# A change to a kernel

A Trainium2 kernel in Tile. Each change is traced through the code before it is run; then its result is given, and at the end why.

## The inputs

From the reference program:

~~~python
D_MODEL = 2048
BATCH = 1
SEQ = 256
DEPTH = 2
DEC_BATCH = 8
DEC_SEQ = 4
PAST_LEN = 2048
PAGE_SIZE = 128
N_MIXERS = 2
N_CONV_LAYERS = (DEPTH + 1) // 2
N_SSM_LAYERS = DEPTH // 2
N_META = 16
D_CONV = D_MODEL
CONV_WIDTH = 3
SSM_GROUP_WIDTH = 16
SSM_GROUPS = D_MODEL // SSM_GROUP_WIDTH
SSM_STATE = 64
D_FF = 4 * D_MODEL
NORM_EPS = 1e-6
kernel_name = "hybrid_shortconv_s5_decoder_step"
~~~

The reference program's inputs, by name, type and shape:

~~~text
x_prompt: float32 [1, 256, 2048]
x_sample: float32 [8, 4, 2048]
state_conv: float32 [1, 8, 2, 2048]
state_ssm_re: float32 [1, 8, 128, 64]
state_ssm_im: float32 [1, 8, 128, 64]
meta_tokens: float32 [16, 2048]
norm_mixer: float32 [2, 2048]
norm_mlp: float32 [2, 2048]
norm_final: float32 [2048]
conv_w_in: float32 [1, 2048, 6144]
conv_w: float32 [1, 3, 2048]
conv_w_out: float32 [1, 2048, 2048]
ssm_lambda_re: float32 [1, 128, 64]
ssm_lambda_im: float32 [1, 128, 64]
ssm_log_step: float32 [1, 128]
ssm_b_re: float32 [1, 128, 64, 16]
ssm_b_im: float32 [1, 128, 64, 16]
ssm_c_re: float32 [1, 128, 16, 64]
ssm_c_im: float32 [1, 128, 16, 64]
ssm_d: float32 [1, 2048]
ssm_glu_w_a: float32 [1, 2048, 2048]
ssm_glu_w_b: float32 [1, 2048, 2048]
mlp_w_up: float32 [2, 2048, 8192]
mlp_w_down: float32 [2, 8192, 2048]
~~~

## The kernel

This version passes the check below. Parts that the changes do not touch are left out, as marked.

~~~python
import math
from contextlib import ExitStack
import concourse.bass as bass
import concourse.tile as tile
from concourse import mybir
from concourse.masks import make_identity
F32 = mybir.dt.float32
F32R = mybir.dt.float32r
I32 = mybir.dt.int32
AF = mybir.ActivationFunctionType
ALU = mybir.AluOpType
PSUM = bass.MemoryType.PSUM
DRAM = bass.MemoryType.DRAM
P = 128
D = 2048
DFF = 8192
NT = D // P
NK = 76
NP = 68
NS = 8
NM = 4
NL = NK - NM
N0 = 4 * NK
N1 = 4 * NL
EPS = 1e-6
LOOK = 2
NRAW = 4
PARTS = (6, 10)
NPHASE1 = 4
BGOFF = 8
ULAG = 2
WP = 5
RATE = (2, 0, 0, 2, 3, 3)
class WeightStream:
    def __init__(self, nc, pool, slots):
        self.nc, self.pool, self.slots = nc, pool, slots
        self.raw, self.split = {}, {}
        self.idx = 0
        self.ndma = 0
        self.nprep = 0
        self.limit = len(slots)
    def dma_to(self, n):
        while self.ndma < min(n, self.limit):
            r = self.pool.tile([P, 2, 512], F32, tag="raw", name="raw", bufs=NRAW)
            self.nc.sync.dma_start(out=r, in_=self.slots[self.ndma][0])
            self.raw[self.ndma] = r
            self.ndma += 1
    def prep_to(self, n):
        while self.nprep < min(n, self.limit):
            i = self.nprep
            self.dma_to(i + 1)
            r = self.raw.pop(i)
            hi = self.pool.tile([P, 2, 512], F32R, tag="whi", name="whi", bufs=3)
            lo = self.pool.tile([P, 2, 512], F32R, tag="wlo", name="wlo", bufs=3)
            self.nc.scalar.activation(out=hi, in_=r, func=AF.Copy)
            eng = self.nc.gpsimd if self.slots[i][1] == "pool" else self.nc.vector
            eng.tensor_tensor(out=lo, in0=r, in1=hi.bitcast(F32), op=ALU.subtract)
            self.split[i] = (hi, lo)
            self.nprep += 1
    def take(self):
        i = self.idx
        self.prep_to(i + LOOK + 1)
        self.dma_to(i + LOOK + 1 + NRAW)
        self.idx += 1
        return self.split.pop(i)
def build(ctx, tc, I, O, dbg=None):
    nc = tc.nc
    V, S, G, T = nc.vector, nc.scalar, nc.gpsimd, nc.tensor
    cp = ctx.enter_context(tc.tile_pool(name="cp", bufs=1))
    wp = ctx.enter_context(tc.tile_pool(name="wp", bufs=1))
    rp = ctx.enter_context(tc.tile_pool(name="rp", bufs=1))
    tp = ctx.enter_context(tc.tile_pool(name="tp", bufs=2))
    pp = ctx.enter_context(tc.tile_pool(name="pp", bufs=1, space=PSUM))
    dp = ctx.enter_context(tc.tile_pool(name="dp", bufs=1, space=DRAM))
    ctx.enter_context(tc.manual_schedule())
    def psum():
        return pp.tile([P, 512], F32, tag="ps", name="ps", bufs=7)
    def psum1():
        return pp.tile([P, 512], F32, tag="px", name="px", bufs=1)
    slots = []
    def wslot(w, k0, c0, eng="dve"):
        slots.append((w[k0 * P:(k0 + 2) * P, c0:c0 + 512].rearrange("(t p) c -> p t c", p=P), eng))
    def wgroup(w, kts, c0, eng="dve"):
        for k0 in range(kts[0], kts[-1] + 1, 2):
            wslot(w, k0, c0, eng)
    KALL = list(range(NT))
    K1 = list(range(PARTS[0]))
    K2 = list(range(PARTS[0], NT))
    def wmlp(l):
        up, down = I["mlp_w_up"][l], I["mlp_w_down"][l]
        for f in range(9):
            if f < 8:
                for mg in range(2):
                    wgroup(up, KALL, f * 1024 + mg * 512)
            if f > 0:
                for mg in range(4):
                    wgroup(down, list(range((f - 1) * 8, f * 8)), mg * 512)
    w_in = I["conv_w_in"][0]
    for mg in range(4):
        for off in (D, 2 * D, 0):
            wgroup(w_in, KALL, off + mg * 512)
    for mg in range(4):
        wgroup(I["conv_w_out"][0], KALL, mg * 512)
    wmlp(0)
    end0 = len(slots)
    glu = [(n, mg) for mg in range(4) for n in ("ssm_glu_w_b", "ssm_glu_w_a")]
    for n, mg in glu[:NPHASE1]:
        wgroup(I[n][0], K1, mg * 512, "pool")
    for n, mg in glu[:NPHASE1]:
        first = n == glu[0][0] and mg == 0
        wgroup(I[n][0], K2[:6], mg * 512, "pool" if first else "dve")
        wgroup(I[n][0], K2[6:], mg * 512)
    for n, mg in glu[NPHASE1:]:
        wgroup(I[n][0], KALL, mg * 512)
    wmlp(1)
    W = WeightStream(nc, wp, slots)
    tasks = []
    bg = []
    heavy = [True]
    def later(fn, delay=1, front=False):
        if front:
            i = 0
            while i < len(tasks) and tasks[i][2]:
                i += 1
            tasks.insert(i, (W.idx + delay, fn, True))
        else:
            tasks.append((W.idx + delay, fn, False))
    pend = []
    def run_pend():
        p = pend[:]
        pend.clear()
        for f in reversed(p):
            f()
    def pop_tasks(n):
        run_pend()
        if tasks and tasks[0][2] and tasks[0][0] <= W.idx:
            tasks.pop(0)[1]()
            if heavy[0]:
                return
        k = 0
        i = 0
        while i < len(tasks) and k < n:
            if not tasks[i][2] and tasks[i][0] <= W.idx:
                tasks.pop(i)[1]()
                k += 1
            else:
                i += 1
    def flush():
        while tasks or pend:
            run_pend()
            if tasks:
                tasks.pop(0)[1]()
    def group(kts, rhs, n, rate=1, fast=False):
        ps = [psum() for _ in range(4)]
        def mm(m, kk, si, hi, lo):
            xh, xl = rhs(kts[si + kk])
            o = ps[m][:, :n]
            wh, wl = hi[:, kk, m * P:(m + 1) * P], lo[:, kk, m * P:(m + 1) * P]
            T.matmul(out=o, lhsT=wh, rhs=xh, start=si == 0 and kk == 0, stop=False)
            T.matmul(out=o, lhsT=wh, rhs=xl, start=False, stop=False)
            T.matmul(out=o, lhsT=wl, rhs=xh, start=False, stop=si + 2 >= len(kts) and kk == 1)
        for si in range(0, len(kts), 2):
            while si == 0 and len(tasks) > 3 and tasks[3][2]:
                tasks.pop(0)[1]()
            run_pend()
            hi, lo = W.take()
            if si + 2 >= len(kts):
                order = [(m, kk) for m in range(4) for kk in range(2)]
            else:
                order = [(m, kk) for kk in range(2) for m in range(4 if si else 3)]
                if si == 0:
                    order += [(3, 0), (3, 1)]
            for m, kk in order[:4]:
                mm(m, kk, si, hi, lo)
            pop_tasks(rate)
            for m, kk in order[4:]:
                mm(m, kk, si, hi, lo)
            if len(tasks) > 5 or fast:
                pop_tasks(rate)
            else:
                run_pend()
            if bg:
                f = bg[0]
                if hasattr(f, "__next__"):
                    if next(f, bg) is bg:
                        bg.pop(0)
                else:
                    bg.pop(0)
                    if f is not None:
                        it = f()
                        if hasattr(it, "__next__"):
                            bg.insert(0, it)
        return ps
    ident = cp.tile([P, P], F32, name="ident")
    ones = cp.tile([P, P], F32, name="ones")
    pv = cp.tile([P, P], F32, name="pv")
    a4 = cp.tile([P, 4, 64], F32, name="a4")
    h = cp.tile([P, NT, N0], F32, name="h")
    acc = cp.tile([P, N0], F32, name="acc")
    rstd = cp.tile([P, N0], F32, name="rstd")
    rstd2 = cp.tile([P, N0], F32, name="rstd2")
    one1 = cp.tile([P, 1], F32, name="one1")
    MIX, MLP, FIN, CONV = 0, 32, 64, 80
    def pcol(base, t):
        return pv[:, base + t:base + t + 1]
# ... lines 206 to 209 left out
    def warm_pe(n):
        ps = psum1()
        for _ in range(n):
            T.matmul(out=ps[:, :P], lhsT=ones, rhs=ones, start=True, stop=True)
    warm_pe(4)
    wc = tp.tile([P, 1], F32, tag="warm", name="wc")
    S.activation(out=wc, in_=one1, func=AF.Sqrt)
    xin = rp.tile([P, 2 * 8 * N0], F32, tag="HID", name="xin", bufs=2)
    xin2 = rp.tile([P, 2 * 8 * N0], F32, tag="HID", name="xin2", bufs=2)
    xc = [xin[:, 0:4096].rearrange("p (j c) -> p j c", j=4), xin2[:, 0:4096].rearrange("p (j c) -> p j c", j=4)]
    big = rp.tile([P, 12000], F32, tag="BIG", name="big")
    vyr = rp.tile([P, 2112], F32, tag="VYR", name="vyr")
# ... lines 222 to 228 left out
    def load_xp(c, n):
        nc.sync.dma_start(out=xc[c // 1024][NM:NP, :, c % 1024:c % 1024 + n], in_=xpr[:, :, c:c + n])
    load_xp(0, 256)
    S.dma_start(out=xc[0][0:NM, :, 0:256], in_=meta[:, :, 0:256])
    S.dma_start(out=xc[0][NP:NK, :, 0:256], in_=xsm[:, :, 0:256])
# ... lines 234 to 245 left out
        G.dma_start(out=xc[hf][0:NM, :, c0:], in_=meta[:, :, cs])
        G.dma_start(out=xc[hf][NP:NK, :, c0:], in_=xsm[:, :, cs])
    G.dma_start(out=prow2[0:32], in_=I["norm_mlp"].rearrange("l (t p) -> (l t) p", p=P))
    G.dma_start(out=prow2[32:48], in_=I["norm_final"].rearrange("(t p) -> t p", p=P))
    G.dma_start(out=prow2[48:96], in_=I["conv_w"][0].rearrange("w (t p) -> (w t) p", p=P))
    scv = big[:16, 4096:4096 + D]
    for b in range(2):
        G.dma_start(out=scv[b * NS:(b + 1) * NS, :], in_=I["state_conv"][0][:, b, :])
    def cols(ap, n):
        v = ap.rearrange("p (j k) -> p j k", j=4)
        return v[:, :, v.shape[2] - n // 4:]
    def square_acc(t, n, eng=None, first=None, tag="sq", late=False):
        hv, av = cols(h[:, t, :], n), cols(acc[:, :n], n)
        if t == 0 if first is None else first:
            S.activation(out=av, in_=hv, func=AF.Square)
            return
        if eng is None:
            sq = tp.tile([P, N0], F32, tag=tag, name="sq")
        else:
            sq = big[:, 7000 + t * N0:7000 + (t + 1) * N0]
        S.activation(out=cols(sq[:, :n], n), in_=hv, func=AF.Square)
        def add():
            (eng if eng is not None and t < 10 else V).tensor_tensor(out=acc[:, :n], in0=acc[:, :n], in1=sq[:, :n], op=ALU.add)
        if late:
            pend.append(lambda: pend.append(add))
        elif eng is None:
            pend.append(add)
        else:
            add()
    def scale_hi(x, t, n, base):
        S.activation(out=cols(x[:, 0, t, :n], n), in_=cols(h[:, t, :], n), func=AF.Copy, scale=pcol(base, t))
    def scale_lo(x, t, n, base):
        V.scalar_tensor_tensor(out=cols(x[:, 1, t, :n], n), in0=cols(h[:, t, :], n), scalar=pcol(base, t),
                               in1=cols(x[:, 0, t, :n], n).bitcast(F32), op0=ALU.mult, op1=ALU.subtract)
    def norm_tile(x, t, n, base, eng=None):
        square_acc(t, n, eng)
        scale_hi(x, t, n, base)
        pend.append(lambda: scale_lo(x, t, n, base))
    def rsqrt_from(ps, s, y, out, then=None):
        V.tensor_scalar(out=s, in0=ps, scalar1=1.0 / D, scalar2=EPS, op0=ALU.mult, op1=ALU.add)
        S.activation(out=out, in_=s, func=AF.Sqrt)
        def rest():
            V.reciprocal(out=y, in_=out)
            V.tensor_tensor(out=out, in0=y, in1=y, op=ALU.mult)
            V.scalar_tensor_tensor(out=out, in0=out, scalar=-0.5, in1=s, op0=ALU.mult, op1=ALU.mult)
            V.scalar_tensor_tensor(out=out, in0=out, scalar=1.5, in1=y, op0=ALU.add, op1=ALU.mult)
            if then is not None:
                then()
        pend.append(rest)
    def make_rstd(n, then=None):
        ps = psum1()
        T.matmul(out=ps[:, :n], lhsT=ones, rhs=acc[:, :n], start=True, stop=True)
        s = tp.tile([P, N0], F32, tag="sq", name="ns")
        y = tp.tile([P, N0], F32, tag="sq", name="ny")
        rsqrt_from(ps[:, :n], s[:, :n], y[:, :n], rstd[:, :n], then)
    xs = rp.tile([P, 2, NT, N0], F32R, tag="XS", name="xs")
    def params():
        ps = psum1()
        T.transpose(out=ps[:, :32], in_=prow[:32], identity=ident[:32, :32])
        V.tensor_copy(out=pv[:, :32], in_=ps[:, :32])
    def params2():
        ps = psum1()
        T.transpose(out=ps[:, :96], in_=prow2[:96], identity=ident[:96, :96])
        pend.append(lambda: V.tensor_copy(out=pv[:, 32:], in_=ps[:, :96]))
    def load_x(t, ps):
        for j in range(4):
            T.transpose(out=ps[:, j * NK:(j + 1) * NK],
                        in_=xc[t // 8][:NK, j, (t % 8) * P:(t % 8 + 1) * P], identity=ident[:NK, :NK])
        return ps
    def load_cp(t, ps):
        V.tensor_copy(out=h[:, t, :], in_=ps[:, :N0])
        scale_hi(xs, t, N0, MIX)
    def load_tile(t):
        ps = load_x(t, psum1())
        def cp():
            load_cp(t, ps)
            pend.append(lambda: scale_lo(xs, t, N0, MIX))
        pend.append(cp)
# ... lines 324 to 337 left out
    load_cp(4, p8[4])
    def lo_of(*ts):
        pend.append(lambda: [scale_lo(xs, t, N0, MIX) for t in ts])
    def squares(t, n):
        for u in range(t, t + n):
            square_acc(u, N0, G, False)
# ... lines 344 to 349 left out
    def load_past():
        ps = psum1()
        for t in range(NT):
            T.transpose(out=ps[:, t * 16:(t + 1) * 16], in_=scv[:, t * P:(t + 1) * P], identity=ident[:16, :16])
        pend.append(lambda: V.tensor_copy(out=past, in_=ps[:, :256].rearrange("p (t r) -> p t r", t=NT)))
    def rstd_conv():
        make_rstd(N0, lambda: V.tensor_tensor(out=rstd2, in0=rstd, in1=rstd, op=ALU.mult))
    d_b = dp.tile([2, 64, P, 16], F32, name="d_b")
    d_c = dp.tile([2, 64, P, 4, 16], F32, name="d_c")
    d_m1 = dp.tile([NT, 2, 64, 4, 2, 64], F32, name="d_m1")
    d_m2 = dp.tile([NT, 2, 64, 4, 2, 64], F32, name="d_m2")
    d_u = dp.tile([D, N0], F32, name="d_u")
    d_t = dp.tile([4, 16, P, 4, 16], F32, name="d_t")
    def prep_tasks():
        L = []
        st = {}
        LOG2E = 1.4426950408889634
        LN2H, LN2L = 0.693359375, -2.12194440e-4
        MAGIC = 12582912.0
        TWO_PI_A, TWO_PI_B = 6.28125, 1.9340515136718750e-3
        TWO_PI_C = 2 * math.pi - TWO_PI_A - TWO_PI_B
        EXPC = [1.0 / math.factorial(k) for k in range(9)]
        def nat(i, n=64):
            return st["vy"][:, i * 64:i * 64 + n]
        def t_alloc():
            st["vy"] = rp.tile([P, 2112], F32, tag="VYR", name="nat")
            st["big"] = rp.tile([P, 12000], F32, tag="BIG", name="prep")
            bg_ = st["big"]
            G.dma_start(out=nat(0), in_=I["ssm_lambda_re"][0])
            G.dma_start(out=nat(1), in_=I["ssm_lambda_im"][0])
            G.dma_start(out=nat(2, 1), in_=I["ssm_log_step"].rearrange("o g -> g o"))
            G.dma_start(out=nat(30, 16), in_=I["ssm_d"][0].rearrange("(g c) -> g c", c=16))
            G.dma_start(out=nat(31, 16), in_=I["norm_mixer"][1].rearrange("(g c) -> g c", c=16))
            G.dma_start(out=bg_[:, 0:1024], in_=I["ssm_b_re"][0].rearrange("g p c -> g (p c)"))
            G.dma_start(out=bg_[:, 1024:2048], in_=I["ssm_b_im"][0].rearrange("g p c -> g (p c)"))
# ... lines 385 to 401 left out
        def t_exp():
            yield from vexp(nat(2, 1), nat(3, 1), nat(4, 1), nat(5, 1), nat(6, 1))
            yield
            V.tensor_scalar(out=nat(7), in0=nat(0), scalar1=nat(3, 1), scalar2=None, op0=ALU.mult)
            yield from vexp(nat(7), nat(24), nat(4), nat(5), nat(6))
# ... lines 407 to 421 left out
        def cmul(o, a, b):
            t = nat(4)
            G.tensor_tensor(out=nat(o), in0=nat(a), in1=nat(b), op=ALU.mult)
            G.tensor_tensor(out=t, in0=nat(a + 1), in1=nat(b + 1), op=ALU.mult)
            G.tensor_tensor(out=nat(o), in0=nat(o), in1=t, op=ALU.subtract)
            G.tensor_tensor(out=nat(o + 1), in0=nat(a), in1=nat(b + 1), op=ALU.mult)
            G.tensor_tensor(out=t, in0=nat(a + 1), in1=nat(b), op=ALU.mult)
            G.tensor_tensor(out=nat(o + 1), in0=nat(o + 1), in1=t, op=ALU.add)
# ... lines 430 to 449 left out
        def t_wnorm():
            for o, n in ((st["big"][:, 0:2048], 128), (nat(30, 16), 1)):
                v = o.rearrange("g (p c) -> g p c", c=16)
                G.tensor_tensor(out=v, in0=v, in1=nat(31, 16).unsqueeze(1).to_broadcast([P, n, 16]), op=ALU.mult)
        def t_pow():
            cmul(10, 8, 8)
            cmul(12, 10, 8)
            cmul(14, 10, 10)
            for n in range(1, 4):
                cmul(16 + 2 * n, 14 + 2 * n, 8)
# ... lines 460 to 475 left out
        def t_w(ri, tau):
            bg_ = st["big"]
            b = [bg_[:, x * 1024:(x + 1) * 1024].rearrange("g (p c) -> g p c", c=16) for x in range(2)]
            tmp = bg_[:, 2048:3072].rearrange("g (p c) -> g p c", c=16)
            wb = bg_[:, 3072:7168].rearrange("g (p t c) -> g p t c", t=4, c=16)
            e = [nat(16 + 2 * tau + x).unsqueeze(2).to_broadcast([P, 64, 16]) for x in range(2)]
            o = wb[:, :, tau, :]
            G.tensor_tensor(out=o, in0=b[ri], in1=e[0], op=ALU.mult)
            G.tensor_tensor(out=tmp, in0=b[1 - ri], in1=e[1], op=ALU.mult)
            G.tensor_tensor(out=o, in0=o, in1=tmp, op=ALU.subtract if ri == 0 else ALU.add)
        def t_wm(ri, tau):
            bg_ = st["big"]
            wb = bg_[:, 3072:7168].rearrange("g (p t c) -> g p t c", t=4, c=16)
            mb = bg_[:, 7168:11264].rearrange("g (j c p) -> g j c p", j=4, c=16)
            S.activation(out=mb[:, 3 - tau], in_=wb[:, :, tau, :].rearrange("g p c -> g c p"), func=AF.Copy)
        def t_wout(ri):
            bg_ = st["big"]
            G.dma_start(out=d_b[ri].rearrange("p g c -> g p c"),
                        in_=bg_[:, 3072:7168].rearrange("g (p t c) -> g p t c", t=4, c=16)[:, :, 0, :])
        def t_m1out(ri, a):
            for g in (2 * a, 2 * a + 1):
                G.dma_start(out=d_m1[:, g % 2, :, g // 2, ri, :],
                            in_=st["big"][g::8, 7168:11264].rearrange("t (x p) -> t x p", p=64))
# ... lines 499 to 508 left out
        def t_cload():
            bg_ = st["big"] = rp.tile([P, 12000], F32, tag="BIG", name="prep2")
            G.dma_start(out=bg_[:, 0:1024], in_=I["ssm_c_re"][0].rearrange("g c p -> g (c p)"))
            G.dma_start(out=bg_[:, 1024:2048], in_=I["ssm_c_im"][0].rearrange("g c p -> g (c p)"))
        def t_cneg():
            bg_ = st["big"]
            G.tensor_scalar(out=bg_[:, 1024:2048], in0=bg_[:, 1024:2048], scalar1=-1.0, scalar2=None, op0=ALU.mult)
        L.extend([t_cload, None, None, None, t_cneg])
        def cbuf(ri, hf):
            off = 4096 + ((ri * 2 + hf) % 2) * 2560
            return st["big"][:, off:off + 2560].rearrange("g (p i c) -> g p i c", p=32, i=5)
# ... lines 520 to 532 left out
        def t_m2out(ri, hf, a):
            cb = cbuf(ri, hf)
            ps_ = slice(hf * 32, hf * 32 + 32)
            if a == 0:
                G.dma_start(out=d_c[ri].rearrange("p g t c -> g p (t c)")[:, ps_, :],
                            in_=cb[:, :, 0:4, :].rearrange("g p t c -> g p (t c)"))
            for g in (2 * a, 2 * a + 1):
                G.dma_start(out=d_m2[:, g % 2, ps_, g // 2, ri, :],
                            in_=cb[g::8, :, 1:5, :].rearrange("t p i c -> t p (i c)"))
# ... lines 542 to 549 left out
        def t_kalloc():
            st["big"] = rp.tile([P, 12000], F32, tag="BIG", name="prep3")
            G.memset(st["big"][:, 2560:6656], 0.0)
            G.dma_start(out=d_t.rearrange("j c (a g) i e -> (j c a) (g i e)", a=2), in_=st["big"][:, 2560:6656])
        def kld(c):
            off = (c % 2) * 1280
            b = st["big"]
            return (b[:, off:off + 256].rearrange("r (g c) -> r g c", g=16),
                    b[:, off + 256:off + 1280].rearrange("r (g x) -> r g x", g=16))
        def t_kload(c):
            wl, cl = kld(c)
            gs = slice(c * 16, c * 16 + 16)
            G.dma_start(out=wl, in_=d_b.rearrange("r p g c -> (r p) g c")[:, gs, :])
            G.dma_start(out=cl, in_=d_c.rearrange("r p g t c -> (r p) g (t c)")[:, gs, :])
        def ks():
            return st["big"][:16, 2560:2560 + 8192].rearrange("r (g t e) -> r g t e", t=4, e=16)
        def t_kmm(c, part):
            wl, cl = kld(c)
            ps = psum1()
            for g in range(part * 8, part * 8 + 8):
                T.matmul(out=ps[:16, g % 8 * 64:(g % 8 + 1) * 64], lhsT=wl[:, g, :], rhs=cl[:, g, :],
                         start=True, stop=True)
            g0 = c * 16 + part * 8
            pend.append(lambda: S.activation(out=ks()[:, g0:g0 + 8].rearrange("r g t e -> r (g t e)"), in_=ps[:16, :512],
                                             func=AF.Copy))
        def t_d():
            tmp = st["big"][:16, 0:2048].rearrange("r (g e) -> r g e", e=16)
            G.tensor_tensor(out=tmp, in0=ident[:16, :16].unsqueeze(1).to_broadcast([16, P, 16]),
                            in1=nat(28, P)[:16].unsqueeze(2).to_broadcast([16, P, 16]), op=ALU.mult)
            G.tensor_tensor(out=ks()[:, :, 0, :], in0=ks()[:, :, 0, :], in1=tmp, op=ALU.add)
        def t_tout(j):
            G.dma_start(out=d_t[j, :, :, j:4, :].rearrange("c g i e -> c g (i e)"),
                        in_=ks()[:, :, 0:4 - j, :].rearrange("c g t e -> c g (t e)"))
# ... lines 583 to 598 left out
    def rhs_of(x):
        return lambda kt: (x[:, 0, kt, :], x[:, 1, kt, :])
    def rhs_hid(b):
        return lambda kt: (b[kt // 8][:, 0, kt % 8, :], b[kt // 8][:, 1, kt % 8, :])
    def split(src, dh, dl):
        S.activation(out=dh, in_=src, func=AF.Copy)
        pend.append(lambda: V.tensor_tensor(out=dl, in0=src, in1=dh.bitcast(F32), op=ALU.subtract))
    def ev_c(t, i, ps):
        if t < 4:
            S.activation(out=ct[i], in_=ps[:, :N0], func=AF.Copy)
        else:
            V.tensor_tensor(out=ct[i], in0=ps[:, :N0], in1=rstd2, op=ALU.mult)
    def ev_h(t, i, ps):
        v = vx[i]
        vn = v[:, 2:6, :].rearrange("p b k -> p (b k)")
        V.tensor_tensor(out=vn, in0=ps[:, :N0], in1=ct[i], op=ALU.mult)
        if t < 4:
            V.tensor_tensor(out=vn, in0=vn, in1=rstd2, op=ALU.mult)
        G.tensor_copy(out=v[:, 0:2, 1:NP], in_=v[:, 4:6, 0:NP - 1])
        G.memset(v[:, 0:2, 0:1], 0.0)
        G.tensor_copy(out=v[:, 0:2, NP:NK], in_=past[:, t, :].rearrange("p (b s) -> p b s", b=2))
        G.tensor_copy(out=ncv[:, t, :].rearrange("p (b k) -> p b k", b=2), in_=v[:, 4:6, NP - 1:NK])
    def taps(t, i):
        v = vx[i].rearrange("p b k -> p (b k)")
        c = ct[i]
        S.activation(out=c, in_=v[:, 0:N0], func=AF.Copy, scale=pcol(CONV, t))
        def rest():
            for w in (1, 2):
                V.scalar_tensor_tensor(out=c, in0=v[:, w * NK:w * NK + N0], scalar=pcol(CONV + 16 * w, t), in1=c,
                                       op0=ALU.mult, op1=ALU.add)
            V.tensor_tensor(out=c, in0=c, in1=rstd, op=ALU.mult)
        pend.append(rest)
    def ev_b(t, i, ps):
        c1 = tp.tile([P, N0], F32, tag="ea", name="c1")
        V.tensor_tensor(out=c1, in0=ps[:, :N0], in1=ct[i], op=ALU.mult)
        zt = z[t // 8]
        split(c1, zt[:, 0, t % 8, :], zt[:, 1, t % 8, :])
    for mg in range(4):
        for part in range(3):
# ... lines 638 to 640 left out
            if mg % 2 == 0 and part == 2:
                z[mg // 2] = rp.tile([P, 2, 8, N0], F32R, tag="HID", name="z", bufs=2)
# ... lines 643 to 654 left out
    def h_add(t, ps, n):
        hv = cols(h[:, t, :], n)
        V.tensor_tensor(out=hv, in0=hv, in1=cols(ps[:, :n], n), op=ALU.add)
    cvt = [None]
    def conv_state_out(c):
        if c == 0:
            cvt[0] = rp.tile([P, 2112], F32, tag="VYR", name="cvt")
        cv = cvt[0]
        ps = psum1()
        for t in range(4):
            T.transpose(out=ps[:18, t * P:(t + 1) * P], in_=ncv[:, c * 4 + t, :], identity=ident)
        def ev():
            S.activation(out=cv[:18, c * 512:(c + 1) * 512], in_=ps[:18, :512], func=AF.Copy)
            if c == 3:
                for b in range(2):
                    G.dma_start(out=O[2][0, 0, b:b + 1, :], in_=cv[b * 9:b * 9 + 1, :D])
                    G.dma_start(out=O[5][0, :, b, :], in_=cv[b * 9 + 1:b * 9 + 9, :D])
        pend.append(ev)
    xs_mlp = rp.tile([P, 2, NT, N0], F32R, tag="XS", name="xs_m0")
    def ev_out(x, t, ps, n, base):
        h_add(t, ps, n)
        norm_tile(x, t, n, base)
    for mg in range(4):
        ps = group(KALL, rhs_hid(z), N0)
# ... lines 679 to 687 left out
    def ev_up(hb, i, ps, n):
        zt = tp.tile([P, N0], F32, tag="ea", name="zt")
        V.tensor_tensor(out=zt[:, :n], in0=ps[:, :n], in1=rstd[:, :n], op=ALU.mult)
        at = tp.tile([P, N0], F32, tag="eb", name="at")
        V.scalar_tensor_tensor(out=at[:, :n], in0=zt[:, :n], scalar=0.0, in1=zt[:, :n], op0=ALU.max, op1=ALU.mult)
        split(at[:, :n], hb[:, 0, i, :n], hb[:, 1, i, :n])
    def mlp(x, n, base, last_ev):
        later(lambda: make_rstd(n), 5)
        hb = [None] * 8
        for f in range(9):
            if f < 8:
                hb[f] = rp.tile([P, 2, 8, N0], F32R, tag="HID", name="hid", bufs=2)
# ... lines 700 to 715 left out
    ssm = {}
    gh = [None, None]
    def ssm_alloc():
        xr = ssm["xr"] = rp.tile([P, 2 * NT * N0], F32, tag="XS", name="ssm_xr")
        ssm["U"] = xr[:, 0:64 * NK].rearrange("p (q k) -> p q k", q=64)
        vy = rp.tile([P, 2112], F32, tag="VYR", name="vy")
        ssm["vy"] = [vy[:NK, i * 512:(i + 1) * 512] for i in range(4)]
        ssm["nvy"] = 0
        b = rp.tile([P, 12000], F32, tag="BIG", name="ssm_big")
        nq = [p * 4 for p in PARTS]
# ... lines 726 to 741 left out
        for pi in range(2):
# ... lines 743 to 745 left out
        tb = rp.tile([P, 2 * 8 * N0], F32, tag="HID", name="ssm_tb", bufs=2)
# ... lines 747 to 755 left out
    def ssm_h0(ri):
        ps = psum()
        for a in range(4):
            T.transpose(out=ps[:, a * P:(a + 1) * P], in_=ssm["h0"][:, ri, a, :], identity=ident)
        pv_ = ps[:, :512].rearrange("p (s q) -> p s q", s=NS)
        def copies():
            for pi in range(2):
                q0, nq = qrange(pi)
                S.activation(out=ssm["SH"][pi][:, NP:NK, ri, :], in_=pv_[:, :, q0:q0 + nq], func=AF.Copy)
        return copies
    def vy_next():
        v = ssm["vy"][ssm["nvy"] % 4]
        ssm["nvy"] += 1
        return v
    def u_out(t):
        nc.sync.dma_start(out=d_u[t * P:(t + 1) * P, :], in_=h[:, t, :])
    def u_in(ta, tb):
        v = d_u.rearrange("(q g c) (j k) -> g j c q k", g=2, c=16, j=4)
        for g2 in range(2):
            for j in range(4):
                r = g2 * 64 + j * 16
                nc.sync.dma_start(out=ssm["U"][r:r + 16, ta * 4:tb * 4, :], in_=v[g2, j][:, ta * 4:tb * 4, :])
    def copy_on(dve, dst, src):
        if dve:
            V.tensor_copy(out=dst, in_=src)
        else:
            S.activation(out=dst, in_=src, func=AF.Copy)
    HALF = (slice(0, 64), slice(64, 128))
    def load_m1(t):
        for g2, g in enumerate(HALF):
            nc.sync.dma_start(out=ssm["m1"][t % 5][g, :, g], in_=d_m1[t, g2].rearrange("x q r p -> x (q r) p"))
    def load_m2(t):
        for g2, g in enumerate(HALF):
            nc.sync.dma_start(out=ssm["m2"][t % 3][g, :, g], in_=d_m2[t, g2].rearrange("x q r p -> x (q r) p"))
    def load_t(t):
        for g2, g in enumerate(HALF):
            nc.sync.dma_start(out=ssm["tt"][t % 4][g, :, g],
                              in_=d_t.rearrange("j c g i e -> (j c) g (i e)")[:, t * 8 + g2:t * 8 + 8:2, :])
    def part_of(t):
        return (0, t) if t < PARTS[0] else (1, t - PARTS[0])
    def st_m1(t):
        m = ssm["m1"][t % 5]
        ws = []
        for qq in range(2):
# ... lines 800 to 804 left out
            w = wring[(t * 2 + qq) % 8]
            if t < PARTS[0] and qq == 1:
                V.tensor_copy(out=w, in_=ps[:NK, :512])
            else:
                S.activation(out=w, in_=ps[:NK, :512], func=AF.Copy)
            ws.append(w)
        ssm[("w", t)] = ws
        if t + 5 < NT:
            load_m1(t + 5)
    def st_m1t(t):
        pi, tl = part_of(t)
        sh = ssm["SH"][pi]
        for qq, w in enumerate(ssm.pop(("w", t))):
            ps = psum()
            for n in range(4):
                T.transpose(out=ps[:, n * NK:(n + 1) * NK], in_=w[:, n * P:(n + 1) * P], identity=ident[:NK, :NK])
            pr = ps[:, :N0].rearrange("p (q r k) -> p q r k", q=2, r=2)
            q0 = tl * 4 + qq * 2
            d1 = sh[:, 1:NP, :, q0:q0 + 2].rearrange("p s r q -> p q r s")
            d2 = sh[:, NK:85, :, q0:q0 + 2].rearrange("p s r q -> p q r s")
            if pi == 0 and qq == 1:
                V.tensor_copy(out=d1, in_=pr[:, :, :, 0:NP - 1])
                V.tensor_copy(out=d2, in_=pr[:, :, :, NP - 1:NK])
            else:
                S.activation(out=d1, in_=pr[:, :, :, 0:NP - 1], func=AF.Copy)
                S.activation(out=d2, in_=pr[:, :, :, NP - 1:NK], func=AF.Copy)
    def m1_run(ts, side):
        for t in ts:
            st_m1(t)
            for _ in range(RATE[t] if side else 0):
                side.pop(0)()
            if t > ts[0]:
                st_m1t(t - 1)
        st_m1t(ts[-1])
    def powers(n):
        pr, pi_ = ssm["pw"]
        t1 = ssm["st"][0][:, 0:64]
        for o, x, y, op in ((pr, pr, pi_, ALU.subtract), (pi_, pi_, pr, ALU.add)):
            G.tensor_tensor(out=o[:, n, :], in0=x[:, n - 1, :], in1=pr[:, 0, :], op=ALU.mult)
            G.tensor_tensor(out=t1, in0=y[:, n - 1, :], in1=pi_[:, 0, :], op=ALU.mult)
            G.tensor_tensor(out=o[:, n, :], in0=o[:, n, :], in1=t1, op=op)
    def qrange(pi):
        q0 = 0 if pi == 0 else PARTS[0] * 4
        return q0, PARTS[pi] * 4
    NBK, LBK = 4, 17
    QCUT = [((0, 12), (12, 24)), ((0, 20), (20, 40))]
    def st_scan(pi):
        sh = ssm["SH"][pi]
        q0, nq = qrange(pi)
        bv = sh[:, 0:NP].rearrange("p (b s) r q -> p b s r q", b=NBK)
        cnt = [0]
        def tmp(nb):
            i = cnt[0] % 6
            cnt[0] += 1
            return tmp2[:, i * 320:i * 320 + nb * 2 * nq].rearrange("p (b r q) -> p b r q", b=nb, r=2)
        def coef(k, nb):
            return a4[:, 2 * k:2 * k + 2, q0:q0 + nq].unsqueeze(1).to_broadcast([P, nb, 2, nq])
        def step(items):
            us = []
            for prev, dst, nb in items:
                u, tr = tmp(nb), tmp(nb)
                V.tensor_tensor(out=u, in0=coef(1, nb), in1=prev[:, :, ::-1, :], op=ALU.mult)
                V.tensor_tensor(out=tr, in0=coef(0, nb), in1=prev, op=ALU.mult)
                us.append((u, tr, dst))
            for u, tr, dst in us:
                V.tensor_tensor(out=dst, in0=dst, in1=u, op=ALU.add)
            for u, tr, dst in us:
                V.tensor_tensor(out=dst, in0=dst, in1=tr, op=ALU.add)
        for k in range(1, LBK - 1):
            step([(bv[:, :, k], bv[:, :, k + 1], NBK)])
        step([(bv[:, 0:3, LBK - 1], bv[:, 1:4, 0], 3), (bv[:, 3:4, LBK - 1], sh[:, NK:NK + 1], 1)])
        pr, pi_ = (x[:, :, q0:q0 + nq] for x in ssm["pw"])
        rot = tmp2[:, 1280:1280 + 6 * nq].rearrange("p (b r q) -> p b r q", b=3, r=2)
        def carry(b):
            c, dst, cr = sh[:, b * LBK], sh[:, (b + 1) * LBK if b < 3 else NK], rot[:, b - 1]
            t = tmp2[:, 1280 + 6 * nq:1280 + 10 * nq].rearrange("p (a r q) -> p a r q", a=2, r=2)
            e, f = (x[:, LBK - 1].unsqueeze(1).to_broadcast([P, 2, nq]) for x in (pr, pi_))
            V.tensor_scalar(out=cr[:, 0], in0=c[:, 1], scalar1=-1.0, scalar2=None, op0=ALU.mult)
            V.tensor_copy(out=cr[:, 1], in_=c[:, 0])
            V.tensor_tensor(out=t[:, 0], in0=e, in1=c, op=ALU.mult)
            V.tensor_tensor(out=t[:, 1], in0=f, in1=cr, op=ALU.mult)
            V.tensor_tensor(out=dst, in0=dst, in1=t[:, 0], op=ALU.add)
            V.tensor_tensor(out=dst, in0=dst, in1=t[:, 1], op=ALU.add)
        for b in range(1, NBK):
            carry(b)
        n = LBK - 1
        for qa, qb in QCUT[pi]:
            m = qb - qa
            t1, t2 = (tmp2[:, i * 640:i * 640 + n * 2 * m].rearrange("p (s r q) -> p s r q", r=2, q=m) for i in range(2))
            er, ei = (x[:, 0:n, qa:qb].unsqueeze(2).to_broadcast([P, n, 2, m]) for x in (pr, pi_))
            for b in range(1, NBK):
                c, cr = (x[:, :, qa:qb].unsqueeze(1).to_broadcast([P, n, 2, m]) for x in (sh[:, b * LBK], rot[:, b - 1]))
                hb = bv[:, b, 1:LBK, :, qa:qb]
                V.tensor_tensor(out=t1, in0=er, in1=c, op=ALU.mult)
                V.tensor_tensor(out=t2, in0=ei, in1=cr, op=ALU.mult)
                V.tensor_tensor(out=hb, in0=hb, in1=t1, op=ALU.add)
                V.tensor_tensor(out=hb, in0=hb, in1=t2, op=ALU.add)
    def st_scan_samples(pi):
        sh = ssm["SH"][pi]
        q0, nq = qrange(pi)
        x, y = (s_[:, 0:NS * nq].rearrange("p (s q) -> p s q", s=NS) for s_ in ssm["st"])
        dst, src = sh[:, NK + 1:NK + 1 + NS], sh[:, NP:NK]
        ar, ai = (a4[:, k, q0:q0 + nq].unsqueeze(1).to_broadcast([P, NS, nq]) for k in (0, 3))
        for ri in range(2):
            d = dst[:, :, ri]
            G.tensor_tensor(out=x, in0=ar, in1=src[:, :, ri], op=ALU.mult)
            G.tensor_tensor(out=y, in0=ai, in1=src[:, :, 1 - ri], op=ALU.mult)
            G.tensor_tensor(out=x, in0=x, in1=y, op=ALU.subtract if ri == 0 else ALU.add)
            G.tensor_tensor(out=d, in0=d, in1=x, op=ALU.add)
    def st_t(t):
        ps = ssm[("y", t)] = psum()
        for ql in range(4):
            T.matmul(out=ps[:NK, ql * P:(ql + 1) * P], lhsT=ssm["U"][:, t * 4 + ql, :], rhs=ssm["tt"][t % 4][:, ql, :],
                     start=ql == 0, stop=False)
        if t + 4 < NT:
            load_t(t + 4)
    def st_y(t):
        pi, tl = part_of(t)
        ps = ssm.pop(("y", t))
        for n in range(8):
            T.matmul(out=ps[:NK, n // 2 * P:(n // 2 + 1) * P], lhsT=ssm["SH"][pi][:, 0:NK, n % 2, tl * 4 + n // 2],
                     rhs=ssm["m2"][t % 3][:, n, :], start=False, stop=n == 7)
        if t + 3 < NT:
            load_m2(t + 3)
        y = ssm[("yt", t)] = vy_next()
        S.activation(out=y.rearrange("k (i g c) -> k g i c", i=4, g=8),
                     in_=ps[:NK, :512].rearrange("k (g i c) -> k g i c", g=8, i=4), func=AF.Copy)
    def g_at(t):
        return gh[t // 8][:, t % 8, :], gh[t // 8][:, 8 + t % 8, :]
    def st_c(t):
        y = ssm.pop(("yt", t)).rearrange("k (i x) -> k i x", i=4)
        ps = psum()
        for i in range(4):
            T.transpose(out=ps[:, i * NK:(i + 1) * NK], in_=y[:, i, :],
                        identity=ident[:NK, :NK])
        gt = tp.tile([P, N0], F32, tag="eb", name="gt")
        S.activation(out=gt[:, :N1].rearrange("p (i k) -> p i k", i=4),
                     in_=ps[:, :N0].rearrange("p (i k) -> p i k", i=4)[:, :, NM:], func=AF.Gelu_apprx_tanh)
        gt_hi, gt_lo = g_at(t)
        S.activation(out=gt_hi, in_=gt[:, :N1], func=AF.Copy)
        G.tensor_tensor(out=gt_lo, in0=gt[:, :N1], in1=gt_hi.bitcast(F32), op=ALU.subtract)
    def warm_sqrt():
        w = tp.tile([P, 1], F32, tag="warm", name="warm")
        S.activation(out=w, in_=one1, func=AF.Sqrt)
    alloc_done = [False]
    def ssm_pre(t):
        def sa():
            if not alloc_done[0]:
                ssm_alloc()
                for n in range(1, LBK):
                    powers(n)
                alloc_done[0] = True
            square_acc(t, N0, tag="ea" if t % 2 else "sq", late=t > 11)
            if t == 5:
                warm_sqrt()
            u_out(t)
            if t == 7:
                later(lambda: u_in(0, 8), ULAG, True)
        later(sa, 1, t > 11)
    heavy[0] = False
    W.limit = end0
    bg += [None] * BGOFF + prep_tasks()
    mlp(lambda: xs_mlp, N0, MLP, ssm_pre)
    assert not bg
    h0_copies = [ssm_h0(ri) for ri in range(2)]
    flush()
    u_in(8, NT)
    ps = psum()
# ... lines 973 to 982 left out
    def scale_u(t):
        u = ssm["U"][:, t * 4:t * 4 + 4, :]
        V.tensor_tensor(out=u, in0=u, in1=rT.unsqueeze(1).to_broadcast([P, 4, NK]), op=ALU.mult)
    TP1 = range(PARTS[0])
    TP2 = range(PARTS[0], NT)
    wb = rp.tile([P, 2 * 8 * N0], F32, tag="HID", name="wb", bufs=2)
    wring = [wb[:NK, i * 512:(i + 1) * 512] for i in range(8)]
    for t in TP1:
        scale_u(t)
    side = [lambda t=t: scale_u(t) for t in TP2]
    m1_run(TP1, side)
    st_scan(0)
    m1_run(TP2, [])
    gh[0] = rp.tile([P, NT, N1], F32R, tag="HID", name="g0", bufs=2)
    st_scan_samples(0)
    st_scan(1)
    for t in range(4):
        load_t(t)
    for t in range(3):
        load_m2(t)
    for t in range(4):
        st_t(t)
    W.limit = len(slots)
    W.dma_to(W.idx + NRAW)
    def y_run(ts):
        ts = list(ts)
        for n, t in enumerate(ts):
            if ("y", t) not in ssm:
                st_t(t)
            st_y(t)
            if n > 0:
                st_c(ts[n - 1])
            if 0 < n <= LOOK + 1:
                W.prep_to(W.idx + n)
        st_c(ts[-1])
    y_run(TP1)
    part = ssm["part"]
    fin = ssm["fin"]
    def fin_copy(pi):
        q0, nq = qrange(pi)
        G.tensor_copy(out=fin[0].rearrange("p (s r q) -> p s r q", s=9, r=2)[:, :, :, q0:q0 + nq],
                      in_=ssm["SH"][pi][:, NK:85])
    fin_copy(0)
    def rhs_g(kt):
        return g_at(kt)
    for gi in range(NPHASE1):
        ps = group(K1, rhs_g, N1, 0)
        for i in range(4):
            S.activation(out=part[:, gi * 4 + i, :], in_=ps[i][:, :N1], func=AF.Copy)
    st_scan_samples(1)
    gh[1] = rp.tile([P, NT, N1], F32R, tag="HID", name="g1", bufs=2)
    y_run(TP2)
    def fin_tr(a):
        ps = psum1()
        n = 4 if a < 2 else 1
        for s in range(n):
            T.transpose(out=ps[:, s * P:(s + 1) * P], in_=fin[0][:, (a * 4 + s) * P:(a * 4 + s + 1) * P], identity=ident)
        S.activation(out=fin[1][:, a * 512:a * 512 + n * P], in_=ps[:, :n * P], func=AF.Copy)
        if a == 2:
            fv = fin[1].rearrange("r (s x) -> r s x", s=9)
            for ri in range(2):
                rows = slice(ri * 64, ri * 64 + 64)
                G.dma_start(out=O[3 + ri][0, 0].rearrange("(q g) p -> q (g p)", g=2), in_=fv[rows, 0, :])
                G.dma_start(out=O[6 + ri][0].rearrange("s (q g) p -> q s (g p)", g=2), in_=fv[rows, 1:9, :])
    fin_copy(1)
    for a in range(3):
        later(lambda a=a: fin_tr(a), 4 + a)
    xs_l1 = [None]
    held = []
    def ev_gb(mg, i, ps, pt):
        sg = ssm["sg"][(mg % 2) * 4 + i]
        src = ps[:, :N1]
        if pt is not None:
            V.tensor_tensor(out=pt, in0=pt, in1=src, op=ALU.add)
            src = pt
        S.activation(out=sg, in_=src, func=AF.Sigmoid)
    def ev_ga(mg, i, ps, pt):
        t = mg * 4 + i
        sg = ssm["sg"][(mg % 2) * 4 + i]
        src = ps[:, :N1]
        if pt is not None:
            V.tensor_tensor(out=pt, in0=pt, in1=src, op=ALU.add)
            src = pt
        V.tensor_tensor(out=sg, in0=sg, in1=src, op=ALU.mult)
        hv = cols(h[:, t, :], N1)
        V.tensor_tensor(out=hv, in0=hv, in1=cols(sg, N1), op=ALU.add)
        (held if hold[0] else tasks).append((W.idx, lambda: norm_l1(t), False))
    def norm_l1(t):
        if xs_l1[0] is None:
            xs_l1[0] = rp.tile([P, 2, NT, N0], F32R, tag="XS", name="xs_m1")
        norm_tile(xs_l1[0], t, N1, MLP + 16)
    hold = [True]
    for gi, (n, mg) in enumerate(glu):
        if gi == NPHASE1 + 1:
            hold[0] = False
            tasks.extend(held)
        ps = group(K2 if gi < NPHASE1 else KALL, rhs_g, N1)
        for i in range(4):
            pt = part[:, gi * 4 + i, :] if gi < NPHASE1 else None
# ... lines 1082 to 1086 left out
    def fin_ev(t):
        def fe():
            if "xf" not in fb:
                fb["xf"] = rp.tile([P, 2 * NT * N0], F32, tag="XS", name="xf")
                fb["out"] = rp.tile([P, 12000], F32, tag="BIG", name="yout")
                warm_sqrt()
            square_acc(t, N1, tag="ea" if t % 2 else "sq", late=t > 11)
            S.activation(out=cols(fb["xf"][:, t * N1:(t + 1) * N1], N1), in_=cols(h[:, t, :], N1), func=AF.Copy,
                         scale=pcol(FIN, t))
        later(fe, 1, t > 11)
    mlp(lambda: xs_l1[0], N1, MLP + 16, fin_ev)
    flush()
    xf, yo = fb["xf"], fb["out"]
    psr = psum()
    accv = acc[:, :N1].rearrange("p (j k) -> p j k", j=4)
    for j in range(4):
        T.matmul(out=psr[:NL, j:j + 1], lhsT=accv[:, j, :], rhs=one1, start=True, stop=True)
# ... lines 1104 to 1108 left out
    for mg in range(4):
        for j in range(4):
            ps = psum()
            for i in range(4):
                t = mg * 4 + i
                T.transpose(out=ps[:NL, i * P:(i + 1) * P], in_=xf[:, t * N1 + j * NL:t * N1 + (j + 1) * NL], identity=ident)
            dst = ov[:, j, mg * 512:(mg + 1) * 512]
            if j % 2:
                V.tensor_scalar(out=dst, in0=ps[:NL, :512], scalar1=rk[:, j:j + 1], scalar2=None, op0=ALU.mult)
            else:
                S.activation(out=dst, in_=ps[:NL, :512], func=AF.Copy, scale=rk[:, j:j + 1])
        cs = slice(mg * 512, mg * 512 + 512)
        nc.sync.dma_start(out=yp[:, :, cs], in_=ov[0:64, :, cs])
        nc.sync.dma_start(out=O[1][:, :, cs], in_=ov[64:72, :, cs])
_INS = ["x_prompt", "x_sample", "state_conv", "state_ssm_re", "state_ssm_im", "meta_tokens",
# ... lines 1124 to 1126 left out
_OUTS = [(1, 256, D), (8, 4, D), (1, 1, 2, D), (1, 1, 128, 64), (1, 1, 128, 64),
         (1, 8, 2, D), (1, 8, 128, 64), (1, 8, 128, 64)]
def kernel(**inputs):
    import numpy as np
    import concourse.bacc as bacc
    from concourse.bass_utils import run_bass_kernel_spmd
    nc = bacc.Bacc("TRN2", target_bir_lowering=False, num_devices=1)
    arrays, ins, outs = {}, {}, []
    for n in _INS:
        a = np.ascontiguousarray(inputs[n])
        arrays[f"in_{n}"] = a
        ins[n] = nc.dram_tensor(f"in_{n}", a.shape, mybir.dt.from_np(a.dtype), kind="ExternalInput").ap()
    for i, s in enumerate(_OUTS):
        outs.append(nc.dram_tensor(f"out_{i}", s, F32, kind="ExternalOutput").ap())
    with tile.TileContext(nc) as tc, ExitStack() as ctx:
        build(ctx, tc, ins, outs)
    r = run_bass_kernel_spmd(nc, [arrays], core_ids=[0])
    return tuple(r.results[0][f"out_{i}"] for i in range(len(_OUTS)))
~~~

## The check

Each version is built for the chip and then run in the instruction-level simulator with its race detector on. The run must end, and the outputs must be finite and agree with the reference within bounds. A version can fail by a data race, a semaphore race, a deadlock, NaN or inf, wrong values, a read of memory that it has not written, or a refusal by the build. The simulator fills memory that was never written with NaN and refuses most reads of bytes that still belong to an earlier tile. Tile gives a tile its slot at its first write; tiles of one tag take their slots in the order in which the code first writes them, while other ready work may be reordered; a deadlock over slots is found when the kernel is built. The race detector takes semaphore waits and drains, with what follows from them, as order. Queue order serves between TensorE's matmuls and transposes, except in the row-tile case below; on another engine it does not order a compute instruction's write after an earlier compute instruction's read, whatever the distance. It also counts as data races, when nothing orders them, two engines on one PSUM bank and 32-partition quadrant, reads included; two matmuls from different row tiles of one tiling mode into one bank and quadrant; and two Pool instructions in which different Q7 cores both read or both write the same 16 partitions, the cores being counted from each operand's start partition. A wait on an engine's compute instruction covers its earlier compute instructions. Most reads of SBUF or PSUM bytes last written under another tensor's name are refused, padding included.

## Change 1, to the kernel above

~~~diff
--- before.py
+++ after.py
@@ -31,6 +31,8 @@
 ULAG = 2
 WP = 5
 RATE = (2, 0, 0, 2, 3, 3)
+YUNITS = (2, 1, 1, 1, 1, 1)
+PUNITS = 1
 class WeightStream:
     def __init__(self, nc, pool, slots):
         self.nc, self.pool, self.slots = nc, pool, slots
@@ -105,7 +107,7 @@
     end0 = len(slots)
     glu = [(n, mg) for mg in range(4) for n in ("ssm_glu_w_b", "ssm_glu_w_a")]
     for n, mg in glu[:NPHASE1]:
-        wgroup(I[n][0], K1, mg * 512, "pool")
+        wgroup(I[n][0], K1, mg * 512)
     for n, mg in glu[:NPHASE1]:
         first = n == glu[0][0] and mg == 0
         wgroup(I[n][0], K2[:6], mg * 512, "pool" if first else "dve")
@@ -150,7 +152,7 @@
             run_pend()
             if tasks:
                 tasks.pop(0)[1]()
-    def group(kts, rhs, n, rate=1, fast=False):
+    def group(kts, rhs, n, rate=1, fast=False, each=None):
         ps = [psum() for _ in range(4)]
         def mm(m, kk, si, hi, lo):
             xh, xl = rhs(kts[si + kk])
@@ -173,6 +175,8 @@
             for m, kk in order[:4]:
                 mm(m, kk, si, hi, lo)
             pop_tasks(rate)
+            if each is not None:
+                each()
             for m, kk in order[4:]:
                 mm(m, kk, si, hi, lo)
             if len(tasks) > 5 or fast:
@@ -872,6 +876,7 @@
                 V.tensor_tensor(out=dst, in0=dst, in1=tr, op=ALU.add)
         for k in range(1, LBK - 1):
             step([(bv[:, :, k], bv[:, :, k + 1], NBK)])
+            yield
         step([(bv[:, 0:3, LBK - 1], bv[:, 1:4, 0], 3), (bv[:, 3:4, LBK - 1], sh[:, NK:NK + 1], 1)])
         pr, pi_ = (x[:, :, q0:q0 + nq] for x in ssm["pw"])
         rot = tmp2[:, 1280:1280 + 6 * nq].rearrange("p (b r q) -> p b r q", b=3, r=2)
@@ -885,8 +890,10 @@
             V.tensor_tensor(out=t[:, 1], in0=f, in1=cr, op=ALU.mult)
             V.tensor_tensor(out=dst, in0=dst, in1=t[:, 0], op=ALU.add)
             V.tensor_tensor(out=dst, in0=dst, in1=t[:, 1], op=ALU.add)
+        yield
         for b in range(1, NBK):
             carry(b)
+        yield
         n = LBK - 1
         for qa, qb in QCUT[pi]:
             m = qb - qa
@@ -899,10 +906,15 @@
                 V.tensor_tensor(out=t2, in0=ei, in1=cr, op=ALU.mult)
                 V.tensor_tensor(out=hb, in0=hb, in1=t1, op=ALU.add)
                 V.tensor_tensor(out=hb, in0=hb, in1=t2, op=ALU.add)
+                yield
+    def advance(n):
+        for _ in range(n):
+            next(scan1, None)
     def st_scan_samples(pi):
         sh = ssm["SH"][pi]
         q0, nq = qrange(pi)
-        x, y = (s_[:, 0:NS * nq].rearrange("p (s q) -> p s q", s=NS) for s_ in ssm["st"])
+        st = ssm["st"] if pi == 0 else [ssm["xr"][:, 2304 + i * 320:2624 + i * 320] for i in range(2)]
+        x, y = (s_[:, 0:NS * nq].rearrange("p (s q) -> p s q", s=NS) for s_ in st)
         dst, src = sh[:, NK + 1:NK + 1 + NS], sh[:, NP:NK]
         ar, ai = (a4[:, k, q0:q0 + nq].unsqueeze(1).to_broadcast([P, NS, nq]) for k in (0, 3))
         for ri in range(2):
@@ -942,7 +954,8 @@
                      in_=ps[:, :N0].rearrange("p (i k) -> p i k", i=4)[:, :, NM:], func=AF.Gelu_apprx_tanh)
         gt_hi, gt_lo = g_at(t)
         S.activation(out=gt_hi, in_=gt[:, :N1], func=AF.Copy)
-        G.tensor_tensor(out=gt_lo, in0=gt[:, :N1], in1=gt_hi.bitcast(F32), op=ALU.subtract)
+        eng = V if t < PARTS[0] else G
+        eng.tensor_tensor(out=gt_lo, in0=gt[:, :N1], in1=gt_hi.bitcast(F32), op=ALU.subtract)
     def warm_sqrt():
         w = tp.tile([P, 1], F32, tag="warm", name="warm")
         S.activation(out=w, in_=one1, func=AF.Sqrt)
@@ -991,11 +1004,13 @@
         scale_u(t)
     side = [lambda t=t: scale_u(t) for t in TP2]
     m1_run(TP1, side)
-    st_scan(0)
+    for _ in st_scan(0):
+        pass
     m1_run(TP2, [])
     gh[0] = rp.tile([P, NT, N1], F32R, tag="HID", name="g0", bufs=2)
     st_scan_samples(0)
-    st_scan(1)
+    scan1 = st_scan(1)
+    advance(1)
     for t in range(4):
         load_t(t)
     for t in range(3):
@@ -1004,7 +1019,7 @@
         st_t(t)
     W.limit = len(slots)
     W.dma_to(W.idx + NRAW)
-    def y_run(ts):
+    def y_run(ts, units=()):
         ts = list(ts)
         for n, t in enumerate(ts):
             if ("y", t) not in ssm:
@@ -1014,22 +1029,28 @@
                 st_c(ts[n - 1])
             if 0 < n <= LOOK + 1:
                 W.prep_to(W.idx + n)
+            if n < len(units):
+                advance(units[n])
         st_c(ts[-1])
-    y_run(TP1)
+    y_run(TP1, YUNITS)
     part = ssm["part"]
     fin = ssm["fin"]
     def fin_copy(pi):
         q0, nq = qrange(pi)
-        G.tensor_copy(out=fin[0].rearrange("p (s r q) -> p s r q", s=9, r=2)[:, :, :, q0:q0 + nq],
-                      in_=ssm["SH"][pi][:, NK:85])
+        dst, src = fin[0].rearrange("p (s r q) -> p s r q", s=9, r=2)[:, :, :, q0:q0 + nq], ssm["SH"][pi][:, NK:85]
+        if pi == 0:
+            S.activation(out=dst, in_=src, func=AF.Copy)
+        else:
+            G.tensor_copy(out=dst, in_=src)
     fin_copy(0)
     def rhs_g(kt):
         return g_at(kt)
     for gi in range(NPHASE1):
-        ps = group(K1, rhs_g, N1, 0)
+        ps = group(K1, rhs_g, N1, 0, each=lambda: advance(PUNITS))
         for i in range(4):
             S.activation(out=part[:, gi * 4 + i, :], in_=ps[i][:, :N1], func=AF.Copy)
-    st_scan_samples(1)
+    for _ in scan1:
+        pass
     gh[1] = rp.tile([P, NT, N1], F32R, tag="HID", name="g1", bufs=2)
     y_run(TP2)
     def fin_tr(a):
@@ -1044,6 +1065,7 @@
                 rows = slice(ri * 64, ri * 64 + 64)
                 G.dma_start(out=O[3 + ri][0, 0].rearrange("(q g) p -> q (g p)", g=2), in_=fv[rows, 0, :])
                 G.dma_start(out=O[6 + ri][0].rearrange("s (q g) p -> q s (g p)", g=2), in_=fv[rows, 1:9, :])
+    st_scan_samples(1)
     fin_copy(1)
     for a in range(3):
         later(lambda a=a: fin_tr(a), 4 + a)
~~~

### Trace

1. The hunks, in order.
- Constants `YUNITS = (2, 1, 1, 1, 1, 1)` and `PUNITS = 1`.
- The K1 slots of `glu[:NPHASE1]` drop "pool", so the `wlo` subtract runs on VectorE.
- `group` gains `each`, called after `pop_tasks(rate)` in each trip.
- `st_scan` becomes a generator: a yield per step, before and after `carry`, and per QCUT block.
- `advance(n)` is added. `st_scan_samples(1)` takes its scratch from `ssm["xr"][:, 2304:2944]`.
- `gt_lo` goes to V for t < 6.
- Scan 0 is drained in place. Scan 1 is created and advanced by 1, then inside `y_run(TP1)` and the phase 1 groups, then drained.
- `fin_copy(0)` moves to ScalarE. `st_scan_samples(1)` moves behind `y_run(TP2)` and the def of `fin_tr`.

2. Slots: `eng` only picks `self.nc.gpsimd` or `self.nc.vector`. The operands are all SBUF tiles from partition 0, and VectorE already does this subtract for other slots. The count and order of `slots` stay the same, so `end0` and `take` are unaffected.

3. Does scan 1 run to its end? The steps k = 1..15 give 15 yields. One comes before the carries and one after, and QCUT gives 2 × 3 = 6. That is 23 yields, so 24 calls of `next`. `advance(1)` makes 1 and YUNITS sums to 7 over n = 0..5, giving 8. K1 has 6 tiles, so a group has 3 trips; 4 groups give 12 more, for 20. `for _ in scan1: pass` runs the rest. Exhaustion inside `advance` would be harmless through `next(scan1, None)`.

4. Does anyone read SH[1] before the scan ends? `y_run(TP1)` has `part_of(t)` = (0, t), so `st_y` reads SH[0]. The phase 1 groups read `gh[0]` through K1. `fin_copy(0)` reads SH[0]. `y_run(TP2)` is the first reader of the scanned SH[1], and it follows the drain. This closes.

5. Does `st_y` need the sample scan? It reads `[:, 0:NK, ...]`, indices 0..75. `st_scan_samples` writes `sh[:, NK + 1:NK + 1 + NS]`, that is 77..84, and reads 68..75. Index 76 belongs to the prompt scan's last carry. So TP2's matmuls need none of its results. `fin_copy(1)` reads 76..84 and comes right after `st_scan_samples(1)`, so the values it copies are final.

6. Scratch in xr: each x and y is 8 × 40 = 320 wide, so columns 2304..2623 and 2624..2943. U covers 64 × 76 = 4864 columns, so the scratch lies in q 30..38 of U, tiles t = 7..9. Is U still needed? `st_t(t)` reads it and the last is t = 15 in `y_run(TP2)`, which is traced before. The Pool write after TensorE's read is a WAR that Tile records on the tile `xr`. Each x and y is written before it is read, and the name is that of xr.

7. Might `part`, `pw` or `fin[0]` lie in 2304..2943? `part` and `fin[0]` are written before TP2 reads U at t = 7..9, so an overlap would already have destroyed U in the passing version. `powers` runs in `sa` before `u_in`, whose DMAs fill these columns, and `pw` is read afterwards by the scans, so it cannot be there either. `sg` and `fin[1]` are first written later in the trace and so do not need to survive the scratch. xr's last accessor in phase 2 remains ahead of `xs_m1`'s first write, as `norm_l1` is held until gi = 5.

8. Where do `tmp2`, `pw` and `st` live? The lines of `ssm_alloc` that place them are left out. The printed sizes are: tmp2 at 6 × 320 = 1920 columns, pw at 2 × 17 × 64 = 2176, st at 2 × 320 = 640. If they lie in `tb`, tag HID with bufs=2, they must be finished before the slot is reused.

9. HID as a question of deadlock: the tiles are `ssm_tb`, `wb`, `g0`, `g1`. g0 is first written in `st_c(0)`, now before scan 1 ends. Would g0 need tb's slot? wb's last readers are the transposes of `st_m1t(15)`, which precede g0's first write, and they do not depend on later work. The slot comes from the free pool, so g0 can take wb's. g1 is first written by `st_c(8)`, within `y_run(TP2)`, after scan 1 is drained. With the sample scratch moved out of `ssm["st"]`, nothing printed touches tb's possible contents after g1. No cycle follows.

10. Might `tmp2` or `pw` share bytes with `part` or `fin[0]`, now that scan 1 overlaps them in time? Earlier the scan ended before those writes, so such a share would have been legal before and would give wrong values now. The deciding lines are left out. By size, SH0 is 85 × 2 × 24 = 4080 and SH1 = 6800. xr behind U leaves 4864, and `part` is 16 × 288 = 4608. No printed line shows a share, so it stays a residual risk.

11. Scan order: `cnt`, `rot` and `tmp` live in the generator's closure, so rotation survives suspension. Scan 0 is exhausted before scan 1 starts, so their use of `tmp2` does not interleave in the trace. The VectorE instructions placed between steps are `wlo` subtracts and `gt_lo`, writing other tiles. A same-engine RAW needs a semaphore by the Trainium skill's VectorE page, and Tile's tracked dependencies supply it.

12. `gt_lo` on V: gt is `eb`, bufs=2. V waits for S's `gt_hi`, which waits for PE transposes, S's y copy and SH[0]. None waits for a later V instruction; slot reuse of gt at t + 2 waits for the subtract at t, already queued. F32R output from VectorE already occurs for `wlo`.

13. `fin_copy(0)` on ScalarE: source [P, 9, 2, 24] in SBUF, destination of the same shape, F32 and three free dims; a Copy in F32 keeps the values. It needs `SH[0][:, 76:85]`, final after scan 0 and `st_scan_samples(0)`. The Pool-to-ScalarE edge is tracked. `fin_copy(1)` writes other q columns.

14. PSUM: `each` adds only SBUF instructions between matmuls of a group, so the four open banks and their start flags stay as they were. `carry` and the QCUT blocks touch no PSUM. `psum` stays at 7 bufs, with the same order of requests.

15. Forecast: no fault is established on the printed lines. The riskiest new access is the Pool scratch at xr 2304..2943 on top of U, closed by its place behind `y_run(TP2)`, whose `st_t` holds U's last read. The HID lifetime closes by the drain of scan 1 before g1. What remains is the unseen placement of `tmp2` and `pw` against `part` and `fin`. A pass is expected.

Verdict before the run: it passes the check (chance of passing: 83 in 100).

### Result

The version passed the check. It also gave the right result on a Trainium2 chip.

## Why change 1 passed

A near version deadlocked:

~~~text
DeadlockException: Deadlock detected!
Tile g1_14872 (needed by I-14970, InstActivation from kernel.py::955) is waiting for a slot of tag 'HID' of pool 'rp' (bufs=2); all of that tag's slots are held by g0_14164, ssm_tb_13107.
If the tiles on a line above must be live at the same time, raise bufs= for their tag or give some of them another tag.
  line 1162, in kernel: with tile.TileContext(nc) as tc, ExitStack() as ctx:
~~~

From that version to this one:

~~~diff
--- before.py
+++ after.py
@@ -914,5 +914,6 @@
         sh = ssm["SH"][pi]
         q0, nq = qrange(pi)
-        x, y = (s_[:, 0:NS * nq].rearrange("p (s q) -> p s q", s=NS) for s_ in ssm["st"])
+        st = ssm["st"] if pi == 0 else [ssm["xr"][:, 2304 + i * 320:2624 + i * 320] for i in range(2)]
+        x, y = (s_[:, 0:NS * nq].rearrange("p (s q) -> p s q", s=NS) for s_ in st)
         dst, src = sh[:, NK + 1:NK + 1 + NS], sh[:, NP:NK]
         ar, ai = (a4[:, k, q0:q0 + nq].unsqueeze(1).to_broadcast([P, NS, nq]) for k in (0, 3))
~~~

The tight place is tag `HID` with `bufs=2`. The near version's message says both slots were held by `g0_14164` and `ssm_tb_13107` while `g1_14872` waited for one at the `gt_hi` activation in `st_c`. The two versions differ only in where `st_scan_samples` takes x and y. With `ssm["st"]` for pi == 1 the scratch keeps `ssm_tb` live until `st_scan_samples(1)`, which this change moves behind `y_run(TP2)`. But `y_run(TP2)`, now ahead of it in the code, holds g1's first write, in `st_c(8)`, which needs a slot before that late use is done. g0 stays live because the later GLU groups read it.

`st = ssm["st"] if pi == 0 else [ssm["xr"][:, 2304 + i * 320:2624 + i * 320] for i in range(2)]` removes that late use. `for _ in scan1: pass` ends the other late work, the scan, before g1. The allocation of `ssm_tb` is printed, but not what is cut from it; the message with the differing lines places `ssm["st"]` there.

The new scratch is safe in turn: columns 2304 to 2943 belong to U, whose last read is `st_t(15)` inside `y_run(TP2)`, ahead of the scratch writes. The slot rule comes from the message and the check's text.

The trace in hindsight. The forecast was right. Step 9 decided it: it named `ssm_tb`, `wb`, g0 and g1, let g0 take wb's slot, put g1's first write at `st_c(8)`, and tied tb's release to the drained scan and to scratch outside `ssm["st"]`. The message confirms that g0 and `ssm_tb` are the two holders. Step 6 covers the other side, U's columns. Steps 8 and 10 rested on the left-out part of `ssm_alloc`. The pass settles the doubt in step 10 for this version: no share of `tmp2` or `pw` with `part` or `fin` spoils the result. The near run supports the guess in step 8 for `st` only; the homes of `tmp2` and `pw` stay unprinted.

To carry over. When work is moved past the first write of a new tile in a full tag, list every buffer that work touches, scratch included, and check that none lives in the tile whose slot is needed. If the scratch moves into another tile, check that the last reader of those bytes comes before it.
